# A change to a kernel

A Trainium2 kernel in raw Bass for eight cores. Each change is traced through the code before it is run; then its result is given, and at the end why.

## The inputs

From the reference program:

~~~python
D_MODEL = 2048
BATCH = 4
SEQ = 2048
DEPTH = 1
DEC_BATCH = 128
DEC_SEQ = 8
PAST_LEN = 16384
PAGE_SIZE = 128
MIX_WIDTH = D_MODEL
GLA_WIDTH = MIX_WIDTH // 2
GMLP_WIDTH = MIX_WIDTH - GLA_WIDTH
GLA_HEADS = 4
GLA_DV = GLA_WIDTH // GLA_HEADS
GLA_DK = GLA_DV // 2
GLA_KEY_WIDTH = GLA_HEADS * GLA_DK
GLA_GATE_RANK = 16
GLA_TAU = 16.0
GLA_CHUNK = 64
GMLP_GROUPS = 8
GMLP_GROUP_DIM = GMLP_WIDTH // GMLP_GROUPS
GMLP_CHUNK = 128
D_FF = -(-8 * D_MODEL // (3 * 256)) * 256
PLE_DIM = 256
EPS = 1e-6
IN_SIZES = (GLA_KEY_WIDTH, GLA_KEY_WIDTH, GLA_WIDTH, GLA_WIDTH, GLA_GATE_RANK, GMLP_WIDTH, GMLP_WIDTH)
IN_WIDTH = sum(IN_SIZES)
kernel_name = 'hybrid_gla_gmlp_step'
def setup_inputs(seed: int = 0) -> dict:
    key = jax.random.key(seed)
    ks = jax.random.split(key, 26)
    def nrm(k, shape, scale):
        return jax.random.normal(k, shape, jnp.float32) * scale
    def gain(k, shape):
        return 1.0 + nrm(k, shape, 0.02)
    return {
        'x_prompt': nrm(ks[0], (BATCH, SEQ, D_MODEL), 1.0),
        'x_sample': nrm(ks[1], (DEC_BATCH, DEC_SEQ, D_MODEL), 1.0),
        'state_gla': nrm(ks[2], (DEPTH, DEC_BATCH, GLA_HEADS, GLA_DK, GLA_DV), 0.3),
        'p_prompt': nrm(ks[3], (DEPTH, BATCH, SEQ, PLE_DIM), 1.0),
        'p_sample': nrm(ks[4], (DEPTH, DEC_BATCH, DEC_SEQ, PLE_DIM), 1.0),
        'g_mix': gain(ks[5], (DEPTH, D_MODEL)),
        'w_in': nrm(ks[6], (DEPTH, D_MODEL, IN_WIDTH), D_MODEL ** -0.5),
        'w_a2': nrm(ks[7], (DEPTH, GLA_GATE_RANK, GLA_KEY_WIDTH), GLA_GATE_RANK ** -0.5),
        'b_a': nrm(ks[8], (DEPTH, GLA_KEY_WIDTH), 0.1),
        'g_gla_norm': gain(ks[9], (DEPTH, GLA_HEADS, GLA_DV)),
        'g_gmlp_ln': gain(ks[10], (DEPTH, GMLP_WIDTH)),
        'b_gmlp_ln': nrm(ks[11], (DEPTH, GMLP_WIDTH), 0.02),
        'w_s': nrm(ks[12], (DEPTH, GMLP_GROUPS, GMLP_CHUNK, GMLP_CHUNK), 0.5 * GMLP_CHUNK ** -0.5),
        'b_s': 1.0 + nrm(ks[13], (DEPTH, GMLP_GROUPS, GMLP_CHUNK), 0.1),
        'g_gmlp_out': gain(ks[14], (DEPTH, GMLP_WIDTH)),
        'w_out': nrm(ks[15], (DEPTH, MIX_WIDTH, D_MODEL), MIX_WIDTH ** -0.5),
        'g_ffn': gain(ks[16], (DEPTH, D_MODEL)),
        'w_ffn_in': nrm(ks[17], (DEPTH, D_MODEL, 2 * D_FF), D_MODEL ** -0.5),
        'w_ffn_out': nrm(ks[18], (DEPTH, D_FF, D_MODEL), D_FF ** -0.5),
        'w_ple': nrm(ks[19], (DEPTH, PLE_DIM, D_MODEL), PLE_DIM ** -0.5),
        'g_ple': gain(ks[20], (DEPTH, D_MODEL)),
        'g_ple_gate': gain(ks[21], (DEPTH, D_MODEL)),
        'w_ple_gate': nrm(ks[22], (DEPTH, D_MODEL, D_MODEL), D_MODEL ** -0.5),
        'g_final': gain(ks[23], (D_MODEL,)),
    }
~~~

## The kernel

This version passes the check below. Parts that the changes do not touch are left out, as marked.

~~~python
import numpy as np
import concourse.bass as bass
import concourse.mybir as mybir
from concourse.bass_utils import run_bass_kernel_spmd
from contextlib import ExitStack
import types
F32 = mybir.dt.float32
BF16 = mybir.dt.bfloat16
AF = mybir.ActivationFunctionType
ALU = mybir.AluOpType
AX = mybir.AxisListType
D = 2048
NPT = 8
NT = 9
NTOK = NT * 128
# ... lines 16 to 27 left out
def _snap(fn, depth=0):
    if not isinstance(fn, types.FunctionType) or depth > 4:
        return fn
    cl = fn.__closure__
    if not cl:
        return fn
    cells = []
    for c in cl:
        try:
            v = c.cell_contents
        except ValueError:
            cells.append(c)
# ... lines 40 to 42 left out
        cells.append(types.CellType(v))
    g = types.FunctionType(fn.__code__, fn.__globals__, fn.__name__, fn.__defaults__, tuple(cells))
    g.__kwdefaults__ = fn.__kwdefaults__
    return g
class Buf:
    __slots__ = ("name", "w", "r", "dsem", "dcnt", "dcls", "alias", "dead")
    def __init__(self, name):
# ... lines 50 to 52 left out
        self.dsem = None
# ... lines 54 to 57 left out
class Op:
    __slots__ = ("kind", "e", "fn", "reads", "writes", "kb", "cost", "prev", "nb", "boost", "tab", "dl")
    def __init__(self, kind, e, fn, reads, writes, kb, cost, prev, nb, boost):
        self.boost = boost
        self.tab = None
        self.dl = None
        self.kind, self.e, self.fn, self.reads, self.writes = kind, e, fn, reads, writes
        self.kb, self.cost, self.prev, self.nb = kb, cost, prev, nb
class Sched:
    def __init__(self, nc, es):
        self.nc = nc
        self.es = es
        self.eng = {"pe": nc.tensor, "act": nc.scalar, "dve": nc.vector, "pool": nc.gpsimd, "sp": nc.sync}
        self.sem = {e: es.enter_context(nc.semaphore("sem_" + e)) for e in self.eng}
        self.cnt = {e: 0 for e in self.eng}
        self.waited = {e: {} for e in self.eng}
        self.dsems = []
        self.pend = []
        self.efree = {}
        self.nsem = 0
        self.nb = 0
        self.space = []
        self.bst = 0.0
        self.dl = None
    def buf(self, name, rng=None):
        b = Buf(name)
        if rng is not None:
            tid, lo, hi = rng
            b.alias = [o for (t2, l2, h2, o) in self.space if t2 != tid and l2 < hi and lo < h2]
            self.space.append((tid, lo, hi, b))
        return b
    def bufs(self, n, name, rngs=None):
        return [self.buf("%s%d" % (name, i), None if rngs is None else rngs[i]) for i in range(n)]
    def _touch(self, bl):
        prev = []
        for b in bl:
            if b.dead:
                raise RuntimeError("buffer %s is used after its memory was given away" % b.name)
            if b.alias:
                prev.extend(b.alias)
                for o in b.alias:
                    o.dead = True
                b.alias = None
        return prev
    def op(self, e, fn, reads=(), writes=(), cost=None, boost=0.0, tab=None):
        if cost is None:
            cost = {"pe": 0.6, "act": 0.6, "dve": 0.7, "pool": 1.2, "sp": 0.2}[e]
        prev = self._touch(list(reads) + list(writes))
        self.pend.append(Op("op", e, _snap(fn), list(reads), list(writes), None, float(cost), prev, 0, boost + self.bst))
        self.pend[-1].tab = tab
        self.pend[-1].dl = self.dl
    def dma(self, e, out, in_, reads=(), writes=(), key=None, after=(), boost=0.0):
        kb = key if key is not None else (writes[0] if writes else reads[0])
        nb = 4.0
        for s in in_.shape:
            nb *= s
# ... lines 114 to 119 stand in the diff
            if w.get(sem, 0) < val:
                self.eng[e].wait_ge(sem, val)
                w[sem] = val
    def _deps(self, o):
        deps = {}
        def add(d):
            for s, v in d.items():
                if deps.get(s, 0) < v:
                    deps[s] = v
        for b in o.reads:
            add(b.w)
        for b in o.writes:
            add(b.w)
            add(b.r)
        for b in o.prev:
# ... lines 135 to 147 left out
    def _emit(self, o):
        e = o.e
        if o.kind == "op":
            self._wait(e, self._deps(o))
            ins = o.fn()
            self.cnt[e] += 1
            ins.then_inc(self.sem[e], 1)
            self._commit((self.sem[e], self.cnt[e]), o.reads, o.writes)
            return
        kb = o.kb
        cls = "sw" if e == "pool" else "hw"
        if kb.dsem is not None and kb.dcls != cls:
            raise RuntimeError("buffer %s used as DMA key from both DGE kinds" % kb.name)
        if kb.dsem is None:
            self.nsem += 1
            kb.dsem = self.es.enter_context(self.nc.semaphore("ds%s%d" % (cls, self.nsem)))
            kb.dcls = cls
# ... lines 165 to 171 stand in the diff
        self.pend = []
        n = len(ops)
        if n == 0:
            return
        lastw, readers, lastkey = {}, {}, {}
        deps = [set() for _ in range(n)]
        for i, o in enumerate(ops):
            d = deps[i]
            for b in o.prev:
                if id(b) in lastw:
                    d.add(lastw[id(b)])
                d.update(readers.get(id(b), ()))
            for b in o.reads:
                if id(b) in lastw:
# ... lines 186 to 190 left out
            if o.kb is not None:
                if id(o.kb) in lastkey:
                    d.add(lastkey[id(o.kb)])
                lastkey[id(o.kb)] = i
            for b in o.reads:
                readers.setdefault(id(b), []).append(i)
# ... lines 197 to 200 left out
        order = list(range(n))
# ... lines 202 to 205 left out
    def _order(self, ops, deps):
# ... lines 207 to 209 left out
        for i, d in enumerate(deps):
            for j in d:
                users[j].append(i)
        bl = [0.0] * n
        for i in range(n - 1, -1, -1):
# ... lines 215 to 218 left out
            own = ops[i].cost + (ops[i].nb / DMA_RATE if ops[i].kind == "dma" else 0.0)
# ... lines 220 to 223 left out
        slack = 0.0 if any(o.dl is not None for o in ops) else SLACK
        ready = {i: 0.0 for i in range(n) if ndep[i] == 0}
        while ready:
            bt = None
            cand = []
            for i, rt in ready.items():
# ... lines 230 to 235 left out
                cand.append((t, u, i))
# ... lines 237 to 239 left out
            for (t, u, i) in cand:
                if u <= bt + slack:
                    k = (-1e4 - bl[i] if ops[i].dl is None else ops[i].dl, i)
# ... lines 243 to 247 left out
            if o.kind == "dma":
                efree[o.e] = bt + (1.1 if o.e == "pool" else 0.42)
                if o.nb < 7e4:
                    fin[i] = bt + o.cost + o.nb / DMA_RATE
                me, ot = ("dma_sw", "dma_hw") if o.e == "pool" else ("dma_hw", "dma_sw")
                t0 = max(bt, efree.get(me, 0.0))
                full = o.nb / DMA_RATE
# ... lines 255 to 259 left out
                if o.nb >= 7e4:
# ... lines 261 to 266 left out
            order.append(i)
# ... lines 268 to 282 left out
    def finish(self):
        self.flush()
        deps = {self.sem[e]: self.cnt[e] for e in self.eng if self.cnt[e] > 0}
        for kb in self.dsems:
            deps[kb.dsem] = kb.dcnt
        for e in self.eng:
            self._wait(e, dict(deps))
class Region:
    tid = 0
    def __init__(self, t, lo, hi):
        self.t, self.lo, self.hi = t, lo // 4, hi // 4
        self.l, self.r = self.lo, self.hi
    def T(self, shape, dt, side="l"):
        p = shape[0]
        n = 1
        for s in shape[1:]:
            n *= s
        words = (n * (2 if dt == BF16 else 4) + 3) // 4
        words = (words + 7) // 8 * 8
        if side == "l":
            off = self.l
            self.l += words
        else:
            self.r -= words
            off = self.r
        assert self.l <= self.r, "region overflow: %d bytes over" % ((self.l - self.r) * 4)
        ap = self.t[0:p, off:off + words]
        if dt == BF16:
            ap = ap.bitcast(BF16)
        ap = ap[:, 0:n]
        if len(shape) == 3:
            ap = ap.rearrange("p (a b) -> p a b", a=shape[1])
        elif len(shape) == 4:
            ap = ap.rearrange("p (a b c) -> p a b c", a=shape[1], b=shape[2])
        Region.tid += 1
        return ap, (Region.tid, off * 4, (off + words) * 4)
# ... lines 319 to 322 left out
def part(rng, off, n):
    return (rng[0], rng[1] + off, rng[1] + off + n)
# ... lines 325 to 332 left out
TAB = {AF.Exp: "exp", AF.Ln: "exp", AF.Silu: "silu", AF.Gelu_apprx_tanh: "gelu", AF.Sigmoid: "sig"}
def build_nc():
    nc = bass.Bass("TRN2", target_bir_lowering=False)
    def din(name, shape):
        return nc.dram_tensor(name, list(shape), F32, kind="ExternalInput").ap()
    def dout(name, shape):
        return nc.dram_tensor(name, list(shape), F32, kind="ExternalOutput").ap()
    xm = din("xm", [NTOK, D])
    xp = din("xp", [NPREV * 128, D])
    pmT = din("pmT", [NT, 128, 2, 128])
# ... lines 343 to 363 left out
    w_pg = din("w_pg", [4, 4, 128, 2048])
    g_fin = din("g_fin", [D])
    y = dout("y", [NTOK, D])
    spo = dout("spo", [128, 4, 256])
    sso = dout("sso", [16, 128, 4, 256])
    vso = dout("vso", [128, 1024])
    with ExitStack() as es:
        S = Sched(nc, es)
        KB = 1024
        TOTAL = 207 * KB
        arena = nc.alloc_sbuf_tensor("arena", [128, TOTAL // 4], F32)
        RO = Region(arena, 0, 18 * KB)
        RM = Region(arena, 18 * KB, 36 * KB)
        RC = Region(arena, 0, 36 * KB)
        RA = Region(arena, 36 * KB, 72 * KB)
# ... lines 379 to 387 stand in the diff
            while True:
                i = rr["pf"]
                rr["pf"] = (i + 1) % 6
                if Bpf[i] not in held:
                    return pf[i], Bpf[i]
        def nextpb():
            i = rr["pb"]
            rr["pb"] = (i + 1) % 2
            return pb[i], Bpb[i]
        def run_streams(*gens):
            gl = [g for g in gens if g is not None]
            while gl:
                for g in list(gl):
                    try:
                        next(g)
                    except StopIteration:
                        gl.remove(g)
        def ACT(out, in_, func, reads, writes, n, ptr=0, **kw):
            S.op("act", lambda: nc.scalar.activation(out=out, in_=in_, func=func, **kw), reads=reads, writes=writes,
                 cost=c_act(n, ptr) + (0.17 if "accum_out" in kw else 0.0), tab=TAB.get(func))
        def ACOPY(out, in_, reads, writes, n):
            S.op("act", lambda: nc.scalar.copy(out=out, in_=in_), reads=reads, writes=writes, cost=c_act(n))
        def DCOPY(out, in_, reads, writes, n, rate=1):
            S.op("dve", lambda: nc.vector.tensor_copy(out=out, in_=in_), reads=reads, writes=writes, cost=c_dve(n, rate))
        def TT(out, a, b, op, reads, writes, n, rate=1):
            S.op("dve", lambda: nc.vector.tensor_tensor(out=out, in0=a, in1=b, op=op), reads=reads, writes=writes,
                 cost=c_dve(n, rate))
        def PTT(out, a, b, op, reads, writes, n):
            S.op("pool", lambda: nc.gpsimd.tensor_tensor(out=out, in0=a, in1=b, op=op), reads=reads, writes=writes,
                 cost=c_pool(n))
        def STT(out, a, s, b, op0, op1, reads, writes, n):
            S.op("dve", lambda: nc.vector.scalar_tensor_tensor(out=out, in0=a, scalar=s, in1=b, op0=op0, op1=op1),
                 reads=reads, writes=writes, cost=c_dve(n))
        def TS(out, a, s1, s2, op0, op1, reads, writes, n, rate=1):
            if s2 is None:
                S.op("dve", lambda: nc.vector.tensor_scalar(out=out, in0=a, scalar1=s1, scalar2=None, op0=op0),
                     reads=reads, writes=writes, cost=c_dve(n, rate))
            else:
                S.op("dve", lambda: nc.vector.tensor_scalar(out=out, in0=a, scalar1=s1, scalar2=s2, op0=op0, op1=op1),
                     reads=reads, writes=writes, cost=c_dve(n, rate))
        def RSTD(out, in_, reads, writes):
            S.op("act", lambda: nc.scalar.activation(out=out, in_=in_, func=AF.Sqrt, bias=EPS, scale=1.0), reads=reads, writes=writes,
# ... lines 430 to 437 left out
        def dense(out_ap, lhs, rhs, nk, reads, writes, n):
            MM([(out_ap, lhs(k), rhs(k), k == 0, k == nk - 1) for k in range(nk)], reads, writes, c_mm(nk, n))
        def TRN(jobs, reads, writes):
# ... lines 441 to 444 left out
            S.op("pe", f, reads=list(reads) + [Bid], writes=writes, cost=0.066 * len(jobs))
        ring_tile = []
        for i in range(4):
# ... lines 448 to 450 left out
            ring_tile.append((t, r[1], r[2]))
        ring_key = S.bufs(4, "ringkey")
        chkey = {0: S.bufs(4, "chkey0"), 3: S.bufs(4, "chkey3")}
        def ring_load(i, src, tag, after=()):
            t, lo, hi = ring_tile[i]
            Region.tid += 1
            b = S.buf("w_" + tag, (Region.tid, lo, hi))
            S.dma("pool", t.rearrange("p (q k) n -> p q (k n)", q=4), src.rearrange("q p n -> p q n"), writes=[b],
                  key=ring_key[i], after=after)
            return t, b
        def win(i, c, tag, after=()):
            return ring_load(i, w_tok[c], tag, after)
        def win_ch(i, src, tag, after=((), (), (), ())):
            lo = ring_tile[i][1]
            Region.tid += 1
            t4 = ring_tile[i][0].rearrange("p k n -> p (k n)").rearrange("p (c k n) -> p c k n", c=4, k=16)
            bs = S.bufs(4, "w_%s_" % tag, [(Region.tid, lo + 4096 * c, lo + 4096 * (c + 1)) for c in range(4)])
            for c in range(4):
                S.dma("pool", t4[:, c, :, :], src[c], writes=[bs[c]], key=chkey[i][c], after=after[c])
            return t4, bs
        def bcast(gt, Bg, vec):
            S.dma("sp", gt, vec.partition_broadcast(128), writes=[Bg])
        ident, r_ = MI.T([128, 128], BF16)
# ... lines 474 to 476 left out
        tri, r_ = MI.T([128, 128], F32)
        Btri = S.buf("tri", r_)
        blk, r_ = MI.T([128, 128], F32)
        Bblk = S.buf("blk", r_)
        ET, r_ = MI.T([128, 16], F32)
# ... lines 482 to 489 left out
        m1 = RA.mark()
        RA.l = RA.lo + 8192
        identf, r_ = RA.T([128, 128], F32)
# ... lines 493 to 506 left out
        walow4, r_ = MI.T([128, 16, 128], BF16)
        Bwalow4 = S.buf("walow4", r_)
        dset(walow4, Bwalow4, 0.0, 1.2)
        walow, r_ = RO.T([128, 16, 16], F32)
        RO.release((RO.lo, RO.hi))
        Bwalow = S.buf("walow", r_)
        S.dma("sp", walow, w_al, writes=[Bwalow], boost=8000.0)
# ... lines 514 to 516 left out
        wa2b, r_ = MI.T([128, 128], F32)
        Bwa2 = [S.buf("wa2b", r_)]
        onec, r_ = MI.T([128, 1], F32)
# ... lines 520 to 522 left out
        m128, r_ = MI.T([128, 512], BF16)
# ... lines 524 to 526 left out
        m8, r_ = MI.T([128, 128], BF16)
# ... lines 528 to 530 left out
        Sf, r_ = MI.T([128, 4, 256], F32)
        BSf = S.bufs(2, "Sf", [part(r_, 0, 2048), part(r_, 2048, 2048)])
        Sb, r_ = MI.T([128, 4, 256], BF16)
        BSb = S.buf("Sb", r_)
        cols, r_ = MI.T([128, 120], F32)
# ... lines 536 to 539 left out
        Bcm = S.bufs(4, "cm", [r_] * 4)
        BcC = S.bufs(3, "cC", [r_] * 3)
        BFd = S.buf("Fd", r_)
        BG0 = S.buf("G0", r_)
        dsm, r_ = MI.T([128, 4, 16], F32)
        Bdsm = S.buf("dsm", r_)
        pcol, r_ = MI.T([128, 8], F32)
# ... lines 547 to 549 left out
        def norm_p1(src, Bsrc, gain, Bg, xn, Bxn, ss, Bss):
            Bxn = list(Bxn)
            ACT(xn, src, AF.Square, Bsrc, Bxn + [Bss], D, scale=float(D) ** -0.5, accum_out=ss[:, 0:1])
            RSTD(ss[:, 1:2], ss[:, 0:1], [Bss], [Bss])
            STT(xn, src, ss[:, 1:2], gain, ALU.mult, ALU.mult, list(Bsrc) + [Bss, Bg], Bxn, D)
        def norm_p2(xn, Bxn, dst, Bdst, eng=("act", "dve")):
            Bxn = list(Bxn)
            for half in range(2):
                bank, Bb = nextpb()
                TRN([(bank[:, j * 128:(j + 1) * 128], xn[:, (half * 8 + j) * 128:(half * 8 + j + 1) * 128]) for j in range(8)],
                    [Bxn[half % len(Bxn)]], [Bb])
                src = bank[:].rearrange("p (k t) -> p k t", k=8)
                if eng[half] == "act":
                    ACOPY(dst(half), src, [Bb], [Bdst[half]], 1024)
                else:
                    DCOPY(dst(half), src, [Bb], [Bdst[half]], 1024, 2)
        def trans_to(jobs_src, Bsrc, dst, Bdst, eng, n):
# ... lines 567 to 569 left out
            if len(dst.shape) == 3:
                src = src.rearrange("p (a b) -> p a b", a=dst.shape[1])
            if eng == "act":
# ... lines 573 to 576 left out
        gmix, r_ = MI.T([128, D], F32)
        Bgmix = S.bufs(4, "gmix", [part(r_, 2048 * i, 2048) for i in range(4)])
        xs, Bxs = [], []
        for i in range(8):
            t_, r_ = (MI, RING[3], RING[1], RING[2])[i // 2].T([128, D], F32)
            xs.append(t_)
            Bxs.append(S.buf("xs%d" % i, r_))
        for i in (1, 2, 3):
            RING[i].release((RING[i].lo, RING[i].hi))
        sw, Bsw = [], []
        for i in range(4):
            t_, r_ = MI.T([128, 2], F32)
            sw.append(t_)
            Bsw.append(S.buf("sw%d" % i, r_))
        xnP, r_ = RC.T([128, 8, D], BF16)
        BxnP = S.bufs(8, "xnP", [part(r_, 4096 * i, 4096) for i in range(8)])
# ... lines 593 to 595 left out
        Bkd[1] = S.bufs(2, "kd1_", [r_] * 2)
        kdtok[0], r_ = MI.T([128, 4, 512], BF16)
        Bkd[0] = S.bufs(2, "kd0_", [r_] * 2)
        UT, r_ = MI.T([128, 4, 512], BF16)
        BUT = S.bufs(4, "UT", [part(r_, 1024 * i, 1024) for i in range(4)])
        grow, r_ = RA.T([128, 512], F32)
        Bgrow = S.buf("grow", r_)
        onerow, r_ = RA.T([128, 128], F32)
        Bonerow = S.buf("onerow", r_)
        RA.release(m1)
        apT, r_ = RA.T([128, 8, 16, 128], BF16)
        psl = lambda t: (t + 4) % 8
        BapT = [S.bufs(2, "apT%d_" % i, [part(r_, 4096 * psl(i), 2048), part(r_, 4096 * psl(i) + 2048, 2048)]) for i in range(8)]
        RA.release((RA.lo, RA.hi))
        RC.release((RC.lo, RC.hi))
        dset(onerow, Bonerow, 1.0)
        alowT, r_ = MI.T([128, 512], F32, "r")
        Balow = S.buf("alowT", r_)
        la, r_ = MI.T([128, 4, 512], F32, "r")
        Bla = S.bufs(4, "la", [part(r_, 2048 * i, 2048) for i in range(4)])
        ekT, r_ = MI.T([128, 4, 512], BF16, "r")
        BekT = S.bufs(4, "ekT", [part(r_, 1024 * i, 1024) for i in range(4)])
        eqT, r_ = MI.T([128, 4, 512], BF16, "r")
        BeqT = S.buf("eqT", r_)
        m_kd = MI.r
        alowS, r_ = MI.T([128, 128], F32, "r")
        BalowS = S.buf("alowS", r_)
        laS, r_ = MI.T([128, 4, 128], F32, "r")
        BlaS = S.bufs(4, "laS", [part(r_, 512 * i, 512) for i in range(4)])
        ekS, r_ = MI.T([128, 4, 128], BF16, "r")
        BekS = S.bufs(4, "ekS", [part(r_, 256 * i, 256) for i in range(4)])
        eqS, r_ = MI.T([128, 4, 128], BF16, "r")
# ... lines 628 to 664 left out
        for n_ in range(8):
# ... lines 666 to 718 left out
        for n_ in range(4):
            prev_norm(n_)
        d1 = prev_decay(1)
        for n_ in range(4, 8):
# ... lines 723 to 752 left out
        aT, r_ = RA.T([128, NT, 16, 128], BF16)
# ... lines 754 to 767 left out
        kT, r_ = MI.T([128, 4, 1024], BF16)
        BkT = [S.bufs(4, "kT%d_" % g, [r_] * 4) for g in range(2)]
        qT, r_ = MI.T([128, 4, 1024], BF16)
        BqT = [S.bufs(4, "qT%d_" % g, [r_] * 4) for g in range(2)]
        ktok, r_ = MI.T([128, 8, 512], BF16)
        Bktok = S.bufs(4, "ktok", [part(r_, 2048 * i, 2048) for i in range(4)])
        kTs, r_ = MI.T([128, 4, 128], BF16)
        BkT.append(S.bufs(4, "kTs", [r_] * 4))
        kTe, r_ = MI.T([128, 4, 128], BF16)
        BkTe = S.buf("kTe", r_)
        qTs, r_ = MI.T([128, 4, 128], BF16)
        BqT.append(S.bufs(4, "qTs", [r_] * 4))
        ktoks, r_ = MI.T([128, 512], BF16)
        Bktoks = S.buf("ktoks", r_)
        vtoks, r_ = MI.T([128, 1024], BF16)
        Bvtoks = S.bufs(2, "vtoks", [r_] * 2)
        vtok, r_ = RM.T([128, 8, 1024], BF16)
# ... lines 785 to 850 left out
        def pair(shape, dt, name, nsub=None, side="r", reg=None, n=2):
# ... lines 852 to 874 left out
        o_s, r_ = RO.T([128, 1024], F32)
# ... lines 876 to 879 left out
        attbs, r_ = MI.T([128, 4, 128], BF16, "r")
# ... lines 881 to 937 left out
        ggla, r_ = MI.T([128, 1024], F32, "r")
# ... lines 939 to 942 left out
        ojunk, r_ = MI.T([128, 256], BF16, "r")
# ... lines 944 to 947 left out
        Tt, r_ = MI.T([128, 4, 256], F32, "r")
        BTt = S.bufs(2, "Tt", [part(r_, 0, 2048), part(r_, 2048, 2048)])
        catO, r_ = RO.T([128, NT, 8, 128], BF16)
# ... lines 951 to 960 left out
        def o_out(t, o2, Bo2):
            i = t % 2
            os_, Bos = oss[i], Boss[i]
            for h in range(4):
                ACT(ojunk, o2[h // 2][:, (h % 2) * 256:(h % 2 + 1) * 256], AF.Square, [Bo2[h // 2]], [Bojunk, Bos], 256,
                    scale=1.0 / 16, accum_out=os_[:, h:h + 1])
# ... lines 967 to 1005 left out
        gu, r_ = RM.T([128, NT, 1024], BF16)
# ... lines 1007 to 1013 left out
        glnbc, r_ = MI.T([128, 1024], F32, "r")
        Bgl = [S.buf("glnbc", r_)]
        blnbc, r_ = MI.T([128, 1024], F32, "r")
        Bgl.append(S.buf("blnbc", r_))
        goutbc, r_ = MI.T([128, 1024], F32, "r")
# ... lines 1019 to 1022 left out
        ws8, r_ = MI.T([128, 8, 8], F32, "r")
        Bws8 = S.buf("ws8", r_)
        S.dma("sp", ws8, w_sTs, writes=[Bws8])
        bT, r_ = MI.T([128, 16], F32, "r")
        BbT = S.buf("bT", r_)
        S.dma("sp", bT, b_sT, writes=[BbT])
        WT, r_ = MI.T([128, 8, 128], BF16, "r")
        BWT = S.buf("WT", r_)
        Wblk, r_ = MI.T([128, 8, 128], BF16, "r")
        BWblk = S.buf("Wblk", r_)
        vn, Bvn = pair([128, 1024], BF16, "vn")
        st, r_ = MI.T([128, 7, NT], F32, "r")
# ... lines 1035 to 1038 left out
        wsb, r_ = MI.T([128, 8, 128], F32, "r")
# ... lines 1040 to 1042 left out
        def spatial_weights():
            TT(WT, wsb, tri.unsqueeze(1).to_broadcast([128, 8, 128]), ALU.mult, [Bwsb, Btri] + Bgv[1], [BWT], 1024)
            for g in range(8):
                TT(Wblk[:, g, :].rearrange("p (j t) -> p j t", j=16), ws8[:, g, :].unsqueeze(1).to_broadcast([128, 16, 8]),
                   blk.rearrange("p (j t) -> p j t", j=16), ALU.mult, [Bws8, Bblk] + Bgv[1], [BWblk], 128)
        BcatM = S.bufs(NT, "catM")
        catM = gu.rearrange("p t (k j) -> p t k j", k=8)
        def stage_a(t):
            for half in range(2):
                bank, Bb = tok_proj(t, Wvg[half])
                ACT(gv[t][:, half * 512:(half + 1) * 512], bank[:], AF.Gelu_apprx_tanh, [Bb], [Bgv[t][half], Bst[t][half]],
                    512, accum_out=st[:, half, t:t + 1])
            ACT(vn[t % 2], gv[t], AF.Square, Bgv[t], [Bvn[t % 2], Bst[t][2]], 1024, scale=1.0 / 32, accum_out=st[:, 2, t:t + 1])
        def stage_s(t0, t1):
# ... lines 1057 to 1059 left out
            TT(col(3), col(0), col(1), ALU.add, bb(0) + bb(1), bb(3), t1 - t0)
            TS(col(3), col(3), 1.0 / 1024, None, ALU.mult, None, bb(3), bb(3), t1 - t0)
            TT(col(4), col(3), col(3), ALU.mult, bb(3), bb(4), t1 - t0)
            TT(col(4), col(2), col(4), ALU.subtract, bb(2) + bb(4), bb(4), t1 - t0)
            RSTD(col(5), col(4), bb(4), bb(5))
        def stage_b(t):
# ... lines 1066 to 1068 left out
            TS(g_, g_, st[:, 3, t:t + 1], st[:, 5, t:t + 1], ALU.subtract, ALU.mult, Bg_ + [Bst[t][3], Bst[t][5]], Bg_, 1024, 2)
            if t < 7:
                PTT(g_, g_, glnbc, ALU.mult, Bg_ + [Bgl[0]], Bg_, 1024)
            else:
                TT(g_, g_, glnbc, ALU.mult, Bg_ + [Bgl[0]], Bg_, 1024)
            if sample:
                TT(g_, g_, blnbc, ALU.add, Bg_ + [Bgl[1]], Bg_, 1024)
                S.dma("sp", vso, g_, reads=Bg_, key=Bg_[0])
                ACOPY(vn[vi], g_, Bg_, [Bvn[vi]], 1024)
            else:
                TT(vn[vi], g_, blnbc, ALU.add, Bg_ + [Bgl[1]], [Bvn[vi]], 1024)
# ... lines 1080 to 1083 left out
        def stage_c(t):
# ... lines 1085 to 1090 left out
            for g in range(8):
                STT(mr[mi][:, g * 128:(g + 1) * 128], mb[g // 4][0][:, (g % 4) * 128:(g % 4 + 1) * 128],
                    bT[:, (8 if sample else 0) + g:(8 if sample else 0) + g + 1], gu[:, t, g * 128:(g + 1) * 128], ALU.add, ALU.mult,
                    [mb[g // 4][1], BbT, Bgu[t][g // 4]], [Bmr[mi][g]], 128)
            s_, Bs_ = st2[mi], Bst2[mi]
            ACT(mn[mi], mr[mi], AF.Square, Bmr[mi], [Bmn[mi], Bs_], 1024, scale=1.0 / 32, accum_out=s_[:, 0:1])
            RSTD(s_[:, 1:2], s_[:, 0:1], [Bs_], [Bs_])
            STT(mn[mi], mr[mi], s_[:, 1:2], goutbc, ALU.mult, ALU.mult, Bmr[mi] + [Bs_, Bgl[2]], [Bmn[mi]], 1024)
        def stage_d(t):
            mi = t % 2
            trans_to([mn[mi][:, j * 128:(j + 1) * 128] for j in range(8)], [Bmn[mi]], catM[:, t, :, :], [BcatM[t]] + Bgu[t], "act", 1024)
        for t in range(NT):
# ... lines 1103 to 1110 left out
        for t in range(NT):
            if t + 1 < NT:
# ... lines 1113 to 1117 left out
        stage_d(NT - 1)
        Wo += [ring_load(0, w_out[2], "o2"), ring_load(3, w_out[3], "o3")]
        RA.release((RA.lo, RA.hi))
        MI.release((m_keep[0], MI.hi))
        gffn, r_ = MI.T([128, D], F32)
# ... lines 1123 to 1125 left out
        h, Bh = [], []
        for t in range(NT):
            if t < 4:
                t_, r_ = RA.T([128, D], F32)
            else:
                t_, r_ = MI.T([128, D], F32, "r")
            h.append(t_)
            Bh.append(S.bufs(4, "h%d_" % t, [r_] * 4))
            S.dma("sp", t_, xm[t * 128:(t + 1) * 128, :], writes=Bh[t])
        bcast(gffn, Bgffn, g_ffn)
        def cat(t, k):
            return catO[:, t, k, :] if k < 8 else catM[:, t, k - 8, :]
        def o_proj(t, db):
            bank, Bb = nextpf()
            dense(bank[:], lambda k: cat(t, k), lambda k: Wo[db][0][:, k, :], 16, [Wo[db][1], BcatO[t], BcatM[t]], [Bb], 512)
            hs = h[t][:, db * 512:(db + 1) * 512]
            TT(hs, bank[:], hs, ALU.add, [Bb, Bh[t][db]], [Bh[t][db]], 512)
        for t in range(NT):
            for db in range(2):
                o_proj(t, db)
        f1 = {}
        def ld_f1(u):
            i = 1 + u % 2
            t_, lo, hi = ring_tile[i]
            Region.tid += 1
            half = (hi - lo) // 2
            bb = [S.buf("f1_%d_%d" % (u, v), (Region.tid, lo + v * half, lo + (v + 1) * half)) for v in range(2)]
            t4 = t_.rearrange("p k (a n) -> p (k a n)", a=2).rearrange("p (v k n) -> p v k n", v=2, k=16)
            for v in range(2):
                S.dma("pool", t4[:, v, :, :].rearrange("p (q k) n -> p q (k n)", q=2), w_f1[u, v].rearrange("q p n -> p q n"), writes=[bb[v]],
                      key=f1key[i - 1][v])
            f1[u] = (t4, bb)
        f1key = [S.bufs(2, "f1key%d" % i) for i in range(2)]
        f2 = {}
        def ld_f2(fb):
            i = 0 if fb % 2 == 0 else 3
            t_, lo, hi = ring_tile[i]
            Region.tid += 1
            b = S.buf("f2_%d" % fb, (Region.tid, lo, hi))
            t3 = t_.rearrange("p k n -> p (k n)").rearrange("p (j n) -> p j n", j=4)
            S.dma("pool", t3, w_f2[fb].rearrange("j p n -> p j n"), writes=[b], key=ring_key[i])
# ... lines 1167 to 1169 left out
        Bf = [[BcatO[t], BcatM[t]] for t in range(NT)]
        def f_norm1(t):
            norm_p1(h[t], Bh[t], gffn, Bgffn, xf[t % 2], [Bxf[t % 2]], sf[t % 2], Bsf[t % 2])
        def f_norm2(t):
            norm_p2(xf[t % 2], [Bxf[t % 2]], lambda hf: (catO if hf == 0 else catM)[:, t, :, :], Bf[t])
        for t in range(NT):
            for db in range(2, 4):
                o_proj(t, db)
# ... lines 1178 to 1180 left out
        f_norm2(NT - 1)
        def fTv(k, t0, t1):
            return (catO if k < 8 else catM)[:, t0:t1, k % 8, :]
# ... lines 1184 to 1186 left out
        fss, r_ = MI.T([128, NT, 6], F32)
        Bfss = S.bufs(NT, "fss", [r_] * NT)
        m_tail = MI.mark()
        hT, BhT = [], []
        for i in range(2):
            t_, r_ = MI.T([128, 4, NTOK], BF16, "r" if i == 0 else "l")
            hT.append(t_)
            BhT.append([S.bufs(3, "hT%d_%d_" % (i, j), [r_] * 3) for j in range(4)])
# ... lines 1195 to 1199 left out
        def ffn1(fb):
            hi = fb % 2
            for uu in range(2):
                u = fb * 2 + uu
                slot, Bs = f1[u]
                for c in range(2):
                    j = uu * 2 + c
                    for gi, (t0, t1) in enumerate(groups):
                        n = (t1 - t0) * 128
                        rd = [b for t in range(t0, t1) for b in Bf[t]]
                        gb, Bgb = nextpf()
                        dense(gb[:, 0:n].rearrange("p (t j) -> p t j", j=128), lambda k: slot[:, 0, k, c * 128:(c + 1) * 128],
                              lambda k: fTv(k, t0, t1), 16, [Bs[0]] + rd, [Bgb], n)
                        ub, Bub = nextpf()
                        dense(ub[:, 0:n].rearrange("p (t j) -> p t j", j=128), lambda k: slot[:, 1, k, c * 128:(c + 1) * 128],
# ... lines 1215 to 1218 left out
                        TT(hT[hi][:, j, t0 * 128:t1 * 128], ub[:, 0:n], sg[i][:, 0:n], ALU.mult, [Bub, Bsg[i]], [BhT[hi][j][gi]], n)
                if u + 2 < 2 * NFB:
                    ld_f1(u + 2)
        def ffn2(fbs, t, sq=None):
            gi = t // 3
            for db in range(4):
                bk, Bbk = nextpf()
                jobs, rd = [], []
                for fb in fbs:
                    hi = fb % 2
                    rd += [f2[fb][1]] + [BhT[hi][j][gi] for j in range(4)]
                    for j in range(4):
                        jobs.append((bk[:], hT[hi][:, j, t * 128:(t + 1) * 128], f2[fb][0][:, j, db * 512:(db + 1) * 512],
                                     len(jobs) == 0, len(jobs) == 4 * len(fbs) - 1))
                MM(jobs, rd, [Bbk], c_mm(len(jobs), 512))
                hs = h[t][:, db * 512:(db + 1) * 512]
                TT(hs, bk[:], hs, ALU.add, [Bbk, Bh[t][db]], [Bh[t][db]], 512)
                if sq is not None:
                    ACT(bk[:], hs, AF.Square, [Bh[t][db]], [Bbk, sq[1]], 512, scale=float(D) ** -0.5, accum_out=sq[0][:, db:db + 1])
        ffn1(0)
        for fb in range(NFB - 2):
            ffn1(fb + 1)
            for t in range(NT):
# ... lines 1242 to 1250 left out
        pg3 = [c_[:, 5:9, :, :].rearrange("p t k j -> p (t k j)").rearrange("p (k n) -> p k n", k=8) for c_ in (catO, catM)]
        Bpg3 = S.bufs(2, "w_pg3_")
        for v in range(2):
            S.dma("pool", pg3[v].rearrange("p (q k) n -> p q (k n)", q=2), w_pg[3, 2 * v:2 * v + 2].rearrange("q p n -> p q n"),
                  writes=[Bpg3[v]] + [(BcatO, BcatM)[v][t] for t in range(5, 9)])
        Wpg[3] = (pg3, Bpg3)
        for t in range(NT):
# ... lines 1258 to 1260 left out
        MI.l, MI.r = m_tail[0], MI.hi - 5 * 8 * KB // 4
        gpl, r_ = MI.T([128, D], F32)
        Bgpl = S.buf("gpl", r_)
        xg, Bxg = [None] * 2, [None] * 2
        xg[1], r_ = MI.T([128, D], BF16)
        Bxg[1] = S.buf("xg1", r_)
        RA.l = RA.lo + 4 * 8 * KB // 4
        xg[0], r_ = RA.T([128, D], BF16)
        Bxg[0] = S.buf("xg0", r_)
        gpg, r_ = MI.T([128, D], F32)
        Bgpg = S.buf("gpg", r_)
        bcast(gpg, Bgpg, g_pg)
        bcast(gpl, Bgpl, g_ple)
        gsl = lambda t: t if t < 5 else t - 5
        def g_norm1(t):
            s_, Bs_ = fss[:, t, :], Bfss[t]
            S.op("dve", lambda: nc.vector.reduce_sum(out=s_[:, 4:5], in_=s_[:, 0:4], axis=AX.X), reads=[Bs_], writes=[Bs_], cost=0.2)
# ... lines 1278 to 1289 stand in the diff
                at(3.5 * t + 5 if t == 0 else T0 + TP * (t - 1), g_norm1, t)
                at(3.5 * t + 6 if t == 0 else T0 + TP * (t - 1) + 1, g_norm2, t)
        wple, r_ = MI.T([128, 2, D], BF16, "r")
        Bwple = S.buf("wple", r_)
        S.dma("pool", wple, w_ple.rearrange("a p n -> p a n"), writes=[Bwple])
        junk, r_ = MI.T([128, 512], BF16, "r")
        Bjunk = S.buf("junk", r_)
        RING[0].release((RING[0].lo, RING[0].hi))
        sig, Bsig = pair([128, 512], F32, "sig", None, "l", RING[0], 4)
        gfin, r_ = RING[0].T([128, D], F32)
        Bgfin = S.buf("gfin", r_)
        bcast(gfin, Bgfin, g_fin)
        scn = [0]
        sigs = {}
        def gate(t, db):
            i = scn[0] % 4
            scn[0] += 1
            w, Bw = Wpg[db]
            gb, Bgb = pf[4 + scn[0] % 2], Bpf[4 + scn[0] % 2]
# ... lines 1309 to 1331 stand in the diff
        def final1(t):
            S.op("dve", lambda: nc.vector.reduce_sum(out=fss[:, t, 4:5], in_=fss[:, t, 0:4], axis=AX.X), reads=[Bfss[t]],
# ... lines 1334 to 1345 stand in the diff
        order_ = (0, 1, 3, 2)
        for t in range(NT):
            b = T0 + TP * t
            at(b, gate, t, order_[0])
# ... lines 1350 to 1365 stand in the diff
        S.finish()
        print("[kernel] sems %d; engine op counts %s" % (S.nsem, S.cnt))
    return nc
_NC_CACHE = {}
def kernel(x_prompt, x_sample, state_gla, p_prompt, p_sample, g_mix, w_in, w_a2, b_a, g_gla_norm, g_gmlp_ln, b_gmlp_ln,
           w_s, b_s, g_gmlp_out, w_out, g_ffn, w_ffn_in, w_ffn_out, w_ple, g_ple, g_ple_gate, w_ple_gate, g_final):
    f = lambda a: np.ascontiguousarray(np.asarray(a, dtype=np.float32))
    x_prompt, x_sample, state_gla, p_prompt, p_sample = f(x_prompt), f(x_sample), f(state_gla), f(p_prompt), f(p_sample)
    wsT = np.ascontiguousarray(f(w_s).reshape(8, 128, 128).transpose(2, 0, 1))
    bsT = f(b_s).reshape(8, 128).T
    win = f(w_in).reshape(D, 5136)
    blocks = lambda w, n: np.ascontiguousarray(w.reshape(16, 128, -1, n).transpose(2, 1, 0, 3))
    quart = lambda w: np.ascontiguousarray(w.reshape(4, 4, 128, -1, 512).transpose(3, 0, 2, 1, 4)).reshape(-1, 4, 128, 2048)
    wa2b = np.zeros((128, 128), np.float32)
    for c in range(4):
# ... lines 1381 to 1398 left out
    for c in range(8):
# ... lines 1400 to 1405 left out
        m = {"xm": np.ascontiguousarray(xm), "xp": np.ascontiguousarray(xp), "pmT": np.ascontiguousarray(pmm.reshape(NT, 128, 2, 128).transpose(0, 3, 2, 1)),
             "st0": np.ascontiguousarray(state_gla[0, 16 * c:16 * c + 16].transpose(0, 2, 1, 3))}
        m.update(shared)
        in_maps.append(m)
# ... lines 1410 to 1412 left out
    res = run_bass_kernel_spmd(nc, in_maps, core_ids=list(range(8)))
# ... lines 1414 to 1416 left out
    sp = np.zeros((1, 4, 4, 128, 256), np.float32)
    ss = np.zeros((1, 128, 4, 128, 256), np.float32)
    vs = np.zeros((1, 128, 8, 1024), np.float32)
    for c in range(8):
# ... lines 1421 to 1424 left out
        if half == 1:
            sp[0, b] = np.asarray(r[c]["spo"]).transpose(1, 0, 2)
        ss[0, 16 * c:16 * c + 16] = np.asarray(r[c]["sso"]).transpose(0, 2, 1, 3)
        vs[0, 16 * c:16 * c + 16] = np.asarray(r[c]["vso"]).reshape(16, 8, 1024)
    return (y_prompt, y_sample, sp, ss, vs)
~~~

## The check

Each version is built for the chip and then run in the instruction-level simulator with its race detector on. The run must end, and the outputs must be finite and agree with the reference within bounds. A version can fail by a data race, a semaphore race, a deadlock, NaN or inf, wrong values, a read of memory that it has not written, or a refusal by the build. The simulator fills memory that was never written with NaN and refuses most reads of bytes that still belong to an earlier tile.

## Change 1, to the kernel above

~~~diff
--- before.py
+++ after.py
@@ -114,6 +114,11 @@
         prev = self._touch(list(reads) + list(writes)) + [b for b in after]
         self.pend.append(Op("dma", e, (out, in_), list(reads), list(writes), kb, 2.6, prev, nb, boost + self.bst))
         self.pend[-1].dl = self.dl
+    def dmaT(self, out, in_, reads=(), writes=()):
+        nb = 2.0 * in_.shape[0] * in_.shape[1]
+        prev = self._touch(list(reads) + list(writes))
+        self.pend.append(Op("dma", "sp", (out, in_, True), list(reads), list(writes), writes[0], 4.0, prev, nb, self.bst))
+        self.pend[-1].dl = self.dl
     def _wait(self, e, deps):
         w = self.waited[e]
         for sem, val in deps.items():
@@ -165,7 +170,10 @@
             self.dsems.append(kb)
         self._wait(e, self._deps(o))
         kb.dcnt += 16
-        self.eng[e].dma_start(out=o.fn[0], in_=o.fn[1]).then_inc(kb.dsem, 16)
+        if len(o.fn) == 3:
+            self.eng[e].dma_start(out=o.fn[0], in_=o.fn[1], transpose=True).then_inc(kb.dsem, 16)
+        else:
+            self.eng[e].dma_start(out=o.fn[0], in_=o.fn[1]).then_inc(kb.dsem, 16)
         self._commit((kb.dsem, kb.dcnt), o.reads, o.writes)
     def flush(self):
         ops = self.pend
@@ -379,9 +387,11 @@
         RING = [Region(arena, (72 + 16 * i) * KB, (88 + 16 * i) * KB) for i in range(4)]
         MI = Region(arena, 136 * KB, TOTAL)
         pf = [es.enter_context(nc.psum_tensor("pf%d" % i, [128, 512], F32)) for i in range(6)]
-        pb = [es.enter_context(nc.psum_tensor("pb%d" % i, [128, 1024], BF16)) for i in range(2)]
-        Bpf = S.bufs(6, "pf")
-        Bpb = S.bufs(2, "pb")
+        for i in range(6, 8):
+            pf.append(es.enter_context(nc.psum_tensor("pf%d" % i, [128, 512], F32)))
+        pb = [pf[i][:].bitcast(BF16) for i in range(6, 8)]
+        Bpf = S.bufs(8, "pf")
+        Bpb = Bpf[6:8]
         rr = {"pf": 0, "pb": 0}
         held = set()
         def nextpf():
@@ -1278,12 +1288,17 @@
             RSTD(s_[:, 5:6], s_[:, 4:5], [Bs_], [Bs_])
             STT(xg[t % 2], h[t], s_[:, 5:6], gpg, ALU.mult, ALU.mult, list(Bh[t]) + [Bs_, Bgpg], [Bxg[t % 2]], D)
         def g_norm2(t):
-            norm_p2(xg[t % 2], [Bxg[t % 2]], lambda hf: (catO if hf == 0 else catM)[:, gsl(t), :, :], Bf[gsl(t)], ("act", "dve"))
+            if t < 2:
+                norm_p2(xg[t % 2], [Bxg[t % 2]], lambda hf: (catO if hf == 0 else catM)[:, gsl(t), :, :], Bf[gsl(t)], ("act", "dve"))
+            else:
+                for hf in range(2):
+                    S.dmaT((catO, catM)[hf][:, gsl(t), :, :], xg[t % 2][:, hf * 1024:(hf + 1) * 1024], [Bxg[t % 2]], [Bf[gsl(t)][hf]])
         def at(d, f, *a):
             S.dl = d
             f(*a)
             S.dl = None
-        T0, TP = 31.2, 17.2
+        ZT = 4
+        T0, TP = 31.2, 15.8
         for t in range(NT):
             at(3.5 * t, ffn2, [NFB - 1], t, (fss[:, t, :], Bfss[t]))
             if t < 5:
@@ -1309,23 +1324,43 @@
             dense(gb[:], lambda k: fTv(k, gsl(t), gsl(t) + 1), lambda k: w[k // 8][:, k % 8, :], 16, Bw + Bf[gsl(t)], [Bgb], 512)
             ACT(sig[i], gb[:], AF.Sigmoid, [Bgb], [Bsig[i]], 512)
             sigs[(t, db)] = i
+        PEB = (0, 1, 2, 3, 6, 7)
+        zb, Bzb = {}, {}
+        def pebank(t, db):
+            i = PEB[(4 * t + db) % 6]
+            return pf[i][:], Bpf[i]
+        def zbuf(t):
+            if t not in zb and t - 2 in zb:
+                zb[t], Bzb[t] = zb[t - 2], Bzb[t - 2]
+            elif t not in zb:
+                RA.l = RA.lo + (t - ZT) * 8 * KB // 4
+                zb[t], r_ = RA.T([128, D], F32)
+                Bzb[t] = S.bufs(4, "z%d_" % t, [part(r_, 2048 * q, 2048) for q in range(4)])
+            return zb[t], Bzb[t]
         def pe(t):
             p_, Bp_ = pT[t % 2], BpT[t % 2]
             s_, Bs_ = pst[t % 2], Bpst[t % 2]
             S.dma("pool", p_, pmT[t], writes=[Bp_])
             for db in range(4):
-                pk, Bpk = pf[db], Bpf[db]
-                dense(pk[:], lambda k: p_[:, k, :], lambda k: wple[:, k, db * 512:(db + 1) * 512], 2, [Bp_, Bwple], [Bpk], 512)
-                ACT(junk, pk[:], AF.Square, [Bpk], [Bjunk, Bs_], 512, scale=float(D) ** -0.5, accum_out=s_[:, db:db + 1])
+                pk, Bpk = pebank(t, db)
+                dense(pk, lambda k: p_[:, k, :], lambda k: wple[:, k, db * 512:(db + 1) * 512], 2, [Bp_, Bwple], [Bpk], 512)
+                ACT(junk, pk, AF.Square, [Bpk], [Bjunk, Bs_], 512, scale=float(D) ** -0.5, accum_out=s_[:, db:db + 1])
             S.op("dve", lambda: nc.vector.reduce_sum(out=s_[:, 4:5], in_=s_[:, 0:4], axis=AX.X), reads=[Bs_], writes=[Bs_], cost=0.2)
             RSTD(s_[:, 5:6], s_[:, 4:5], [Bs_], [Bs_])
             for db in range(4):
-                pk, Bpk = pf[db], Bpf[db]
-                STT(pk[:], pk[:], s_[:, 5:6], gpl[:, db * 512:(db + 1) * 512], ALU.mult, ALU.mult, [Bpk, Bs_, Bgpl], [Bpk], 512)
+                pk, Bpk = pebank(t, db)
+                o_, Bo_ = pk, Bpk
+                if t >= ZT:
+                    z_, Bz_ = zbuf(t)
+                    o_, Bo_ = z_[:, db * 512:(db + 1) * 512], Bz_[db]
+                STT(o_, pk, s_[:, 5:6], gpl[:, db * 512:(db + 1) * 512], ALU.mult, ALU.mult, [Bpk, Bs_, Bgpl], [Bo_], 512)
         def mix(t, db):
             i = sigs[(t, db)]
-            pk, Bpk = pf[db], Bpf[db]
-            TT(sig[i], pk[:], sig[i], ALU.mult, [Bpk, Bsig[i]], [Bsig[i]], 512)
+            if t < ZT:
+                pk, Bpk = pebank(t, db)
+            else:
+                pk, Bpk = zb[t][:, db * 512:(db + 1) * 512], Bzb[t][db]
+            TT(sig[i], pk, sig[i], ALU.mult, [Bpk, Bsig[i]], [Bsig[i]], 512)
             hs = h[t][:, db * 512:(db + 1) * 512]
             TT(hs, hs, sig[i], ALU.add, [Bsig[i], Bh[t][db]], [Bh[t][db]], 512)
             ACT(sig[i], hs, AF.Square, [Bh[t][db]], [Bsig[i], Bfss[t]], 512, scale=float(D) ** -0.5, accum_out=fss[:, t, db:db + 1])
@@ -1334,12 +1369,25 @@
                  writes=[Bfss[t]], cost=0.2)
             RSTD(fss[:, t, 5:6], fss[:, t, 4:5], [Bfss[t]], [Bfss[t]])
         def final2(t):
-            w = 1024 if t < 8 else 512
-            for q in range(D // w):
-                hs = h[t][:, q * w:(q + 1) * w]
-                Bhh = Bh[t][q * w // 512:(q + 1) * w // 512]
-                STT(hs, hs, fss[:, t, 5:6], gfin[:, q * w:(q + 1) * w], ALU.mult, ALU.mult, Bhh + [Bfss[t], Bgfin], Bhh, w)
-                S.dma("sp" if q % 2 == 0 or t < 8 else "act", y[t * 128:(t + 1) * 128, q * w:(q + 1) * w], hs, reads=Bhh, key=Bhh[0])
+            for q in range(2):
+                hs = h[t][:, q * 1024:(q + 1) * 1024]
+                Bhh = Bh[t][2 * q:2 * q + 2]
+                STT(hs, hs, fss[:, t, 5:6], gfin[:, q * 1024:(q + 1) * 1024], ALU.mult, ALU.mult, Bhh + [Bfss[t], Bgfin], Bhh, 1024)
+                S.dma("sp", y[t * 128:(t + 1) * 128, q * 1024:(q + 1) * 1024], hs, reads=Bhh, key=Bhh[0])
+        def last_gain(db):
+            hs = h[NT - 1][:, db * 512:(db + 1) * 512]
+            PTT(hs, hs, gfin[:, db * 512:(db + 1) * 512], ALU.mult, [Bh[NT - 1][db], Bgfin], [Bh[NT - 1][db]], 512)
+        def last_out(db, eng):
+            t = NT - 1
+            hs = h[t][:, db * 512:(db + 1) * 512]
+            B_ = [Bh[t][db]]
+            if eng == "act":
+                ACT(hs, hs, AF.Copy, B_ + [Bfss[t]], B_, 512, 1, scale=fss[:, t, 5:6])
+            elif eng == "dve":
+                TS(hs, hs, fss[:, t, 5:6], None, ALU.mult, None, B_ + [Bfss[t]], B_, 512, 2)
+            else:
+                STT(hs, hs, fss[:, t, 5:6], gfin[:, db * 512:(db + 1) * 512], ALU.mult, ALU.mult, B_ + [Bfss[t], Bgfin], B_, 512)
+            S.dma("act" if eng == "act" else "sp", y[t * 128:(t + 1) * 128, db * 512:(db + 1) * 512], hs, reads=B_, key=B_[0])
         def to_sqrt(b):
             S.op("act", lambda: nc.scalar.activation(out=pst[0][:, 4:5], in_=pst[0][:, 4:5], func=AF.Sqrt, bias=EPS, scale=1.0),
                  reads=[Bpst[0], b], writes=[Bpst[0]], cost=0.2, tab="sqrt")
@@ -1350,16 +1398,28 @@
             if t == 0:
                 for n_, db in enumerate(order_[1:]):
                     at(b + 3.5 * n_ + 3.5, gate, t, db)
-            at(b + 4.5 if t else b + 12, pe, t)
-            at(b + 9, mix, t, order_[0])
+            last = t == NT - 1
+            if t < ZT:
+                at(b + 1.5 if t else b + 12, pe, t)
+            if t + 1 < NT and t >= ZT:
+                at(b + 9.2, pe, t + 1)
+            at(b + (4.5 if last else 9), mix, t, order_[0])
             for n_, db in enumerate(order_[1:]):
                 if t > 0:
                     at(b + 3.5 * n_ + 3.5, gate, t, db)
-                at(b + 3.5 * n_ + 10, mix, t, db)
-            if t == NT - 1:
+                at(b + 3.5 * n_ + (8 if last else 10), mix, t, db)
+                if last and n_ < 3:
+                    at(b + 3.5 * n_ + 8.1, last_gain, order_[n_])
+            if t == ZT - 1:
+                at(b + 12.2, pe, t + 1)
+            if last:
                 at(b + TP - 1, to_sqrt, Bsig[sigs[(t, order_[3])]])
-            at(b + TP + 5.5 if t < 8 else b + TP + 8, final1, t)
-            at(b + TP + 22 if t < 8 else b + TP + 9, final2, t)
+                at(b + TP + 4, final1, t)
+                for db, eng in zip((order_[3], order_[0], order_[1], order_[2]), ("stt", "act", "dve", "act")):
+                    at(b + TP + 5, last_out, db, eng)
+            else:
+                at(b + TP + 5.5, final1, t)
+                at(b + TP + (22 if t < 7 else 7), final2, t)
             if t + 5 < NT:
                 at(T0 + TP * (t + 4), g_norm1, t + 5)
                 at(T0 + TP * (t + 4) + 1, g_norm2, t + 5)
~~~

### Trace

1. Hunks in order.
 - `dmaT` adds an sp-queue DMA op with a 3-tuple `fn`, keyed on `writes[0]`.
 - `_emit` issues it with `transpose=True`.
 - PSUM: `pb0/pb1` become fp32 `pf6/pf7` with bf16 views, and `Bpb = Bpf[6:8]`.
 - `g_norm2` transposes by DMA for t>=2; `ZT=4`, and `TP` becomes 15.8.
 - `pebank`, `zbuf` and `pe`/`mix` use six rotating banks, and two SBUF z tiles for t>=4.
 - `final2` is simplified, and `last_gain`/`last_out` are new for tile 8.
 - The tail loop reorders `pe`, `mix` and the finals.

2. `dmaT`. The `Op` constructor takes ten arguments, and ten are passed: "dma", "sp", tuple, reads, writes, key, 4.0, prev, nb, bst. `nb` is 2·128·1024 = 262144. `_emit` tests `len(o.fn) == 3`, and ordinary DMAs hold two entries, so the branch is unambiguous. It increments by 16, and `kb.dcnt += 16` precedes it, so the committed value matches the increment.

3. Can the key clash in class? The keys are `Bf[gsl(t)][hf]`, that is `BcatO` or `BcatM`. The pool load of `pg3` also writes cat buffers 5 to 8, but `kb = key if key is not None else (writes[0]...)` gives `Bpg3[v]`, its first write. Slots used by `dmaT` are 2, 3, 4 for t=2..4 and 0, 1, 2, 3 for t=5..8. No printed line makes these buffers a "sw" key. Ten semaphores are added; the kernel's total is not printed, so the semaphore limit cannot be checked here.

4. Is the transpose legal? The source is `xg[t % 2][:, hf*1024:(hf+1)*1024]`, bf16, 128 partitions, in SBUF. The destination is `[128, 8, 128]` bf16 in SBUF. The Trainium skill's DMA page asks for HWDGE, an SBUF destination, a 2-byte dtype, partitions in multiples of 16 and 32-byte alignment. The queue is sp. Region sizes are rounded to 8 words, 32 bytes; halves start 2048 bytes apart and a cat slot is 2048 bytes. Each rule holds. The gate reads `fTv(k, gsl(t), gsl(t)+1)`, so it needs out[p,k,t] = in[t,128k+p]. How the builder maps a 2-D source to this 3-D destination is not printed; this is the natural block order but remains an open risk.

5. Do two transposing streams meet? The same page warns that transposes on different streams corrupt each other. Every `dmaT` is on "sp", and no other printed line passes `transpose=True`. One stream remains, and ordinary DMAs beside it are allowed.

6. Source and destination hazards. `g_norm1(t+2)` writes `Bxg[t%2]`, which the DMA lists as a read, so the STT waits on its semaphore. `g_norm2(5)` is emitted at the end of iteration 0, after all four gates of tile 0 that read slot 0; `Bf[0]` carries their PE count. The last case t=8 writes slot 3 after the gates of tile 3. Gates list `Bf[gsl(t)]` as reads, so they wait for the full DMA count.

7. PSUM tensors. Eight fp32 tiles of 2 KiB fill exactly eight banks, as six plus two did before. `nextpf` still runs modulo 6, so only `nextpb` and `pebank` hand out 6 and 7. Both use the same `Buf` objects, since `Bpb = Bpf[6:8]`; a transpose for tiles 0 or 1 is ordered with matmuls there. `pb` is now an AP, and `bank[:, ...]` and `bank[:]` still index it. Could bf16 transpose bits disturb a sum? `dense` sets its first flag at `k == 0`, and each bank holds one group, so bits are cleared first.

8. `pebank` by hand. t=0: banks 0,1,2,3. t=1: 6,7,0,1. t=2: 2,3,6,7. t=3: 0,1,2,3. t=4: 6,7,0,1. t=8 has 32%6=2: banks 2,3,6,7. Gates use 4 and 5. For t<4 each `mix(t)` is appended before `pe(t+1)`, so the matmul's write waits for the reader. The deadline argument only chooses among ready operations, while `deps` follow append order.

9. `zbuf` by hand. z4 starts at `RA.lo`, z5 at 8 KiB. t=6 finds `t-2=4` and reuses z4; t=7 reuses z5; t=8 reuses z4. z4 lies on h0 and z5 on h1, as the first four h tiles sit in RA; xg0 begins at 32 KiB and is clear. Is h0 touched after it dies? Its final use is `final2(0)`, appended in iteration 0; `pe(4)` is appended in iteration 3. h1 ends in iteration 1, and `pe(5)` comes in iteration 4. `_touch` adds the aliased buffers to `prev`, so z waits for the y stores that read h0. The asserted `l <= r` has 8 or 16 KiB used of 36.

10. z order. In iteration 4 `pe(5)` is appended before `mix(4)`, but writes z5. In iteration 5 `pe(6)` rewrites z4 after `mix(4)` was appended, so that write waits. In iteration 7 `pe(8)` writes z4 after `mix(6)`. At t=8, `t + 1 < NT` is false. Every tile has exactly one `pe`: 0..3 directly, 4 at `t == ZT - 1`, 5..8 ahead. The producing STT has one PSUM tensor input and an SBUF output, which VectorE may take.

11. Last tile. `order_` is (0,1,3,2). `last_gain` runs for order_[0], [1], [2], that is 0, 1, 3, each after its `mix`. Is the square taken before the gain? The `ACT` in `mix` reads `Bh[8][db]` and is appended earlier, so the pool write waits for it. `last_out` then gives block 2 the STT with `gfin`, and blocks 0, 1, 3 only the scale. Each block receives gain and rstd once. `PTT` has SBUF operands only, legal for GpSimd.

12. `ACT(..., AF.Copy, scale=fss[:, t, 5:6])` uses a [128,1] pointer scale; the Trainium skill's ScalarE page allows such operands in an affine step. Whether Copy accepts one in this builder is not printed. The act-queue store shares the "hw" class with the h loads. The store's reads put it behind the ACT's count. The other tiles store both halves through sp, as before.

13. Weighing. No unordered pair or overwritten live value was found. The riskiest new access is the DMA transpose into `catO/catM`: `Bf[gsl(t)]` closes its ordering and the one-queue rule its stream. Its shape mapping, the Copy scale and the semaphore total are the remaining doubts. The forecast is a pass; a failure would most likely be a build refusal of the transpose.

Verdict before the run: it passes the check (chance of passing: 66 in 100).

### Result

The version passed the check. It also gave the right result on a Trainium2 chip.

## Why change 1 passed

A near version failed with a data race:

~~~text
PsumBankConflict: PSUM bank conflict (core 0): Activation READ(pf0) and the earlier DVE READ(pf0) both use PSUM bank 0, partitions 0-31, and nothing orders them: the earlier instruction is DVE instruction #1129 and engine Activation is only synchronized with DVE instructions through #1124.
Prior Instruction I-15534 : DVE TensorTensor out=[dt.float32@arena_set+18432:[[52992, 128], [1, 512]]] in=[dt.float32@pf0_set:[[512, 128], [1, 512]], dt.float32@arena_set+18432:[[52992, 128], [1, 512]]] op=AluOpType.mult  update:S[sem_dve]++1
[cut]
~~~

From that version to this one:

~~~diff
--- before.py
+++ after.py
@@ -1402,5 +1402,5 @@
             if t < ZT:
                 at(b + 1.5 if t else b + 12, pe, t)
-            if t + 1 < NT and t >= ZT - 1:
+            if t + 1 < NT and t >= ZT:
                 at(b + 9.2, pe, t + 1)
             at(b + (4.5 if last else 9), mix, t, order_[0])
@@ -1411,4 +1411,6 @@
                 if last and n_ < 3:
                     at(b + 3.5 * n_ + 8.1, last_gain, order_[n_])
+            if t == ZT - 1:
+                at(b + 12.2, pe, t + 1)
             if last:
                 at(b + TP - 1, to_sqrt, Bsig[sigs[(t, order_[3])]])
~~~

It holds because every `mix` of tiles 0 to 3 is appended before the next `pe` reuses its bank. The weak place is tile 4. By `PEB[(4 * t + db) % 6]`, tile 3 holds banks 0, 1, 2, 3 and tile 4 takes 6, 7, 0, 1. So `pe(4)` reuses `pf0`, which `mix(3, 0)` reads directly because `t < ZT`.

The passing version appends `pe(4)` under `if t == ZT - 1:`, after the loop that issues the last `mix(3, db)`. Its matmul then waits for those readers.

The near version's `t >= ZT - 1` appended `pe(4)` before `mix(3, ...)`. The DVE `TensorTensor` in the message multiplies `pf0` by an arena tile, likely `mix(3, 0)`. The Activation read is likely `pe(4)`'s Square of block 2. The printed `_deps` and `flush` lines order readers against writers, with no printed edge between two readers. The deciding rule is the skill page's and the message's: two engines may not touch one bank and quadrant unordered, reads included. By append order that `mix` would also have read tile 4's value; no run shows it.

In the passing version, `pe`'s Square and STT reads are chained through `s_`. For `t < ZT` the STT writes the bank before `mix` reads it.

The trace in hindsight. The forecast was right. Step 8 decided it: "for t<4 each `mix(t)` is appended before `pe(t+1)`" holds for `pe(4)` through the `t == ZT - 1` block, and step 10 placed that call. Recounting gives the same banks for t=0 to 4 and for 8. Steps 7, 8 and 10 did not ask whether two engines' reads of one bank are ordered, which is what the near version tripped; in the printed lines `s_` and the STT's write close it within one tile, and between tiles the next `pe`'s matmul, which waits for the earlier readers and for which its Square waits, closes it. Steps 3, 4 and 12 left open the semaphore total, the transpose's shape mapping and the pointer scale on Copy. The pass, and the right result on the chip, settle those three for this kernel.

To carry over. When work for the next tile is moved ahead of the current tile's reads and PSUM banks rotate, compute each tile's banks and check append order at the tile where the schedule switches. Check also that two engines' reads of one bank are ordered.
